# A change to a kernel

A Trainium2 kernel in raw Bass. Each change is traced through the code before it is run; then its result is given, and at the end why.

## The inputs

From the reference program:

~~~python
D_MODEL = 1024
BATCH = 1
SEQ = 512
DEPTH = 1
DEC_BATCH = 8
DEC_SEQ = 1
PAST_LEN = 2048
PAGE_SIZE = 128
ATT_HEADS = 8
ATT_HEAD_DIM = 64
ATT_WIDTH = ATT_HEADS * ATT_HEAD_DIM
MOBA_BLOCK = 256
MOBA_TOPK = 3
ATT_QUERY_CHUNK = 64
M_HEADS = 4
M_WIDTH = D_MODEL
M_V_DIM = M_WIDTH // M_HEADS
M_QK_DIM = M_V_DIM // 2
M_QK_WIDTH = M_HEADS * M_QK_DIM
M_CONV = 4
M_CHUNK = 64
NORM_EPS = 1e-6
NEG_SCORE = -1e30
COLUMN_WIDTHS = (ATT_WIDTH, ATT_WIDTH, ATT_WIDTH, ATT_WIDTH, 2 * M_QK_WIDTH, M_WIDTH, M_WIDTH, M_WIDTH,
                 2 * M_HEADS, D_MODEL, D_MODEL)
kernel_name = "moba_mlstm_gated_parallel_decoder_step"
F32 = jnp.float32
_drawn_inputs = setup_inputs
def setup_inputs(seed: int = 0) -> dict:
    key = jax.random.key(seed)
    ks = jax.random.split(key, 24)
    n_pages = PAST_LEN // PAGE_SIZE
    n_phys = (DEC_BATCH * n_pages * 5) // 4
    d_in = sum(COLUMN_WIDTHS)
    def nrm(k, shape, s=1.0):
        return s * jax.random.normal(k, shape, F32)
    page_table = jax.random.permutation(ks[0], n_phys)[:DEC_BATCH * n_pages]
    page_table = page_table.reshape(DEC_BATCH, n_pages).astype(jnp.int32)
    b_if = jnp.concatenate([nrm(ks[1], (DEPTH, M_HEADS), 0.1),
                            jnp.linspace(3.0, 6.0, M_HEADS, dtype=F32)[None] + nrm(ks[2], (DEPTH, M_HEADS), 0.1)],
                           axis=-1)
    return {
        "x_prompt": nrm(ks[3], (BATCH, SEQ, D_MODEL)),
        "x_sample": nrm(ks[4], (DEC_BATCH, DEC_SEQ, D_MODEL)),
        "cache_k": nrm(ks[5], (DEPTH, n_phys, PAGE_SIZE, ATT_HEADS, ATT_HEAD_DIM)),
        "cache_v": nrm(ks[6], (DEPTH, n_phys, PAGE_SIZE, ATT_HEADS, ATT_HEAD_DIM)),
        "state_C": nrm(ks[7], (DEPTH, DEC_BATCH, M_HEADS, M_V_DIM, M_QK_DIM)),
        "state_n": nrm(ks[8], (DEPTH, DEC_BATCH, M_HEADS, M_QK_DIM)),
        "state_m": nrm(ks[9], (DEPTH, DEC_BATCH, M_HEADS), 0.5),
        "state_conv": nrm(ks[10], (DEPTH, DEC_BATCH, M_CONV - 1, 2 * M_QK_WIDTH)),
        "page_table": page_table,
        "c_prompt": nrm(ks[11], (BATCH, D_MODEL)),
        "c_sample": nrm(ks[12], (DEC_BATCH, D_MODEL)),
        "w_ada": nrm(ks[13], (DEPTH, D_MODEL, 3 * D_MODEL), 0.5 * D_MODEL ** -0.5),
        "b_ada": nrm(ks[14], (DEPTH, 3 * D_MODEL), 0.02),
        "norm_g": 1.0 + nrm(ks[15], (DEPTH, D_MODEL), 0.05),
        "w_in": nrm(ks[16], (DEPTH, D_MODEL, d_in), D_MODEL ** -0.5),
        "b_if": b_if,
        "w_conv": nrm(ks[17], (DEPTH, M_CONV, 2 * M_QK_WIDTH), M_CONV ** -0.5),
        "b_conv": nrm(ks[18], (DEPTH, 2 * M_QK_WIDTH), 0.02),
        "m_norm_g": 1.0 + nrm(ks[19], (DEPTH, M_WIDTH), 0.05),
        "w_att": nrm(ks[20], (DEPTH, ATT_WIDTH, D_MODEL), ATT_WIDTH ** -0.5),
        "w_mlstm": nrm(ks[21], (DEPTH, M_WIDTH, D_MODEL), M_WIDTH ** -0.5),
        "w_out": nrm(ks[22], (DEPTH, D_MODEL, D_MODEL), D_MODEL ** -0.5),
        "final_g": 1.0 + nrm(ks[23], (D_MODEL,), 0.05),
    }
def setup_inputs(seed=0):
    import zlib
    import numpy as np
    out = dict(_drawn_inputs(seed))
    spreads = {}
    factors = {'cache_k': 8.0, 'cache_v': 8.0, 'm_norm_g': 8.0}
    for name, (base, spread) in spreads.items():
        noise = np.random.default_rng([zlib.crc32(name.encode()), seed]).standard_normal(out[name].shape)
        drawn = base * np.exp(spread * noise) if base else spread * noise
        out[name] = __import__('jax').numpy.asarray(drawn.astype(out[name].dtype))
    for name, factor in factors.items():
        out[name] = (out[name] * factor).astype(out[name].dtype)
    return out
~~~

## The kernel

This version passes the check below. Parts that the changes do not touch are left out, as marked.

~~~python
from contextlib import ExitStack
import concourse.bass as bass
from concourse import mybir
ALU = mybir.AluOpType
ACT = mybir.ActivationFunctionType
F32 = mybir.dt.float32
F32R = mybir.dt.float32r
I32 = mybir.dt.int32
AX = mybir.AxisListType.X
P = 128
D = 1024
KT = D // P
T = 512
TT = T // P
B = 8
NT = T + B
HALF = NT // 2
AH, DH = 8, 64
AW = AH * DH
PAIRS = AW // P
MH, MQ, MV = 4, 128, 256
# ... lines 22 to 27 left out
KSCALE = MQ ** -0.5
CQ, CK, CV, CZ = 0, 512, 1024, 1536
CMQK, CMV, CMO, CMZ = 2048, 3072, 4096, 5120
# ... lines 31 to 38 stand in the diff
V_G, V_MG, V_BC, V_WC, V_BA = 0, 8, 16, 24, 56
V_ROWS = V_BA + 24
class Chain:
    def __init__(self, eng, sem):
        self.eng, self.sem, self.base, self.k = eng, sem, 0, 0
    def __call__(self, ins):
        ins.then_inc(self.sem, 1)
# ... lines 46 to 50 left out
    def end(self, trips):
        assert self.k == self.per, (self.k, self.per)
        self.base, self.k = self.start + trips * self.per, 0
def decoder_step(nc, I, O):
# ... lines 55 to 58 left out
    w_att = I["w_att"][0].rearrange("(k p) n -> p k n", p=P)
    w_ml = I["w_mlstm"][0].rearrange("(k p) n -> p k n", p=P)
    w_out = I["w_out"][0].rearrange("(k p) n -> p k n", p=P)
    pages_k = I["cache_k"][0].rearrange("n t h d -> t n (h d)")
    pages_v = I["cache_v"][0].rearrange("n t h d -> t n (h d)")
    state_c = I["state_C"][0].rearrange("b h (u v) d -> v b (h u) d", v=P)
    new_c = O["C_s"][0].rearrange("b h (u v) d -> v b (h u) d", v=P)
    n_phys = I["cache_k"].shape[1]
    with ExitStack() as ctx:
# ... lines 68 to 70 left out
        def sem(name):
            assert name not in names
            names.add(name)
            return ctx.enter_context(nc.semaphore(name))
        ps = ctx.enter_context(nc.psum_tensor("ps", [P, 8, 512], F32))
        def zps(slot):
            return ps[:, 2 * slot:2 * slot + 2, 0:HALF]
        def halves(ap):
            return ap.rearrange("p (a n) -> p a n", a=2)
        ident = sb("ident", [P, P])
        ones = sb("ones", [P, P])
        cmask = sb("cmask", [P, P])
        upper = sb("upper", [P, P])
        rowsel = sb("rowsel", [B, B + 2, P])
# ... lines 85 to 92 left out
        hH = sb("hH", [P, KT, NT], F32R)
        hL = sb("hL", [P, KT, NT], F32R)
        hS = sb("hS", [P, KT, B])
        wraw = sb("wraw", [P, 4, KT, P])
        wH = sb("wH", [P, 2, KT, P], F32R)
        wL = sb("wL", [P, 2, KT, P], F32R)
        with nc.sbuf_tensor("sb_gated", [P, 6240], F32) as gated:
            pass
        ymT = gated[:, 0:4160].rearrange("p (k n) -> p k n", k=KT)
        yaT = gated[:, 4160:6240].rearrange("p (k n) -> p k n", k=PAIRS)
        uH = sb("uH", [P, KT, NT], F32R)
# ... lines 104 to 114 left out
        yaH = sb("yaH", [P, PAIRS, NT], F32R)
        yaL = sb("yaL", [P, PAIRS, NT], F32R)
        uL = sb("uL", [P, KT, NT], F32R)
        sb("arenaA_rest", [P, 10240 - 8320])
        arenaB = sb("arenaB", [P, 11900])
        used = [0]
        def work(n, shape=None, **kw):
            ap = arenaB[:, used[0]:used[0] + n]
            used[0] += n
            assert used[0] <= 11900, used
            return ap.rearrange(shape, **kw) if shape else ap
# ... lines 126 to 131 left out
        used[0] = 0
        qT = work(NT)
        kT = work(NT)
        vT = work(NT)
# ... lines 136 to 140 left out
        used[0] = 0
# ... lines 142 to 154 left out
        selm = work(P)[0:MH, :]
        used[0] = 0
        sga = work(KT * NT, "p (k n) -> p k n", k=KT)
        sgm = work(KT * NT, "p (k n) -> p k n", k=KT)
# ... lines 159 to 167 stand in the diff
        xN = work(TT * D, "p (j n) -> p j n", j=TT)
        yO = work(D)
        xs2 = work(D)[0:B, :]
        fg = work(D)
# ... lines 172 to 186 left out
        scr = sb("scr", [P, 1536])
# ... lines 188 to 202 left out
        cmpB = scr[0:B, 512:1024].rearrange("p (h n m) -> p h n m", h=AH, n=NBLK)
        pen = sb("pen", [B, AH * NBLK])
        pend = scr[0:B, 1024:1536].rearrange("p (b n) -> p b n", b=B)
        mxA = sb("mxA", [P, B * AH])
# ... lines 207 to 213 stand in the diff
        vS = sb("vS", [P, KT, B])
        wsc = sb("wsc", [P, TT])
        dl = sb("dl", [P, 4, TT])
        ssm = sb("ssm", [P, TT])
        kqN = sb("kqN", [B, 2 * AW])
# ... lines 219 to 222 left out
        abc = sb("abc", [P, B, 2 * MH])
        rbc = sb("rbc", [P, B, MH])
        dgS = sb("dgS", [B, B, 2 * MH])
        Cq = sb("Cq", [P, KT, B])
        sqS = sb("sqS", [P, KT, B])
        rmsS = sb("rmsS", [P, MH, B])
        ld_c, ld_vec, ld_small, ld_x, ld_xs = (sem(n) for n in ("ld_c", "ld_vec", "ld_small", "ld_x", "ld_xs"))
        ld_st, ld_n, ld_fin, ld_xo = (sem(n) for n in ("ld_st", "ld_n", "ld_fin", "ld_xo"))
# ... lines 231 to 233 left out
        ld_C = [sem(f"ld_C{i}") for i in range(2)]
        hi_done = sem("hi_done")
        lo_done = sem("lo_done")
        z_done = sem("z_done")
        z_free = sem("z_free")
# ... lines 239 to 252 left out
        sel_pe, sel_dve, sel_act = sem("sel_pe"), sem("sel_dve"), sem("sel_act")
        vsum_rdy, ys_mm, ys_ev, selm_rdy, mb_mm, w_exp, w_rdy, mlast_rdy, wsc_rdy = (
            sem(n) for n in ("vsum_rdy", "ys_mm", "ys_ev", "selm_rdy", "mb_mm", "w_exp", "w_rdy", "mlast_rdy", "wsc_rdy"))
        cv_rdy, sg_rdy, qk_rdy, st_mm, vt_mm, vt_ev, mpt_rdy, kt_mm, kw_rdy = (
            sem(n) for n in ("cv_rdy", "sg_rdy", "qk_rdy", "st_mm", "vt_mm", "vt_ev", "mpt_rdy", "kt_mm", "kw_rdy"))
        pv_mm, hn_ev, rs1_rdy, rs2_rdy, hn_rdy, cc_mm, c_ev, ht_mm, ym_done, v_one = (
            sem(n) for n in ("pv_mm", "hn_ev", "rs1_rdy", "rs2_rdy", "hn_rdy", "cc_mm", "c_ev", "ht_mm", "ym_done", "v_one"))
# ... lines 260 to 267 stand in the diff
            sem(n) for n in ("st_k", "st_v", "st_misc", "st_pre", "st_c", "st_C", "st_y"))
        dve_chain, act_chain, pool_chain = sem("dve_chain"), sem("act_chain"), sem("pool_chain")
# ... lines 270 to 272 left out
        def _(sp):
            def tile(j, n, src):
                sp.wait_ge(lo_done, n + 1)
                sp.dma_start(wraw[:, j % 4, 0:src.shape[1], :], src).then_inc(ld_w[j % 4], 16)
# ... lines 277 to 304 left out
            sp.wait_ge(ld_small, 64)
            def att_tile(j, t):
                return w_in[:, :, bass.ds(t * P + (CQ, CK, CV, CZ)[j], P)]
            def ml_tile(j, h):
                col, by = ((CMQK, MQ), (CMQK + MH * MQ, MQ), (CMV, MV), (CMV + P, MV), (CMO, MV), (CMO + P, MV),
                           (CMZ, MV), (CMZ + P, MV))[j]
# ... lines 311 to 320 stand in the diff
            def attention(t, following, tt_):
                n = T_ATT + 4 * t + 4
                tile(0, n, following(0, tt_))
# ... lines 324 to 343 left out
                    step(pages_v, s, 8 + s // 4 + 1, 4 * s)
# ... lines 345 to 371 stand in the diff
                    sp.dma_start(fg, I["final_g"].rearrange("(o n) -> o n", o=1).broadcast_to([P, D])).then_inc(ld_xo, 16)
            sp.wait_ge(y_rdy, TT + 1)
            sp.dma_start(O["y_p"].rearrange("o (j p) d -> p (o j) d", p=P), xN).then_inc(st_y, 16)
            sp.dma_start(O["y_s"].rearrange("b o d -> (b o) d"), xs2).then_inc(st_y, 16)
            sp.wait_ge(st_y, 32)
        @block.tensor
        def _(pe):
            mm = nc.tensor.matmul
            tr = nc.tensor.transpose
            def ztile(j, n, xH, xL, ks=KT, part_ready=None):
                pe.wait_ge(lo_done, n + 5)
                pe.wait_ge(z_free, n + 1)
                s = j % 2
                for k in range(ks):
                    if part_ready:
                        pe.wait_ge(part_ready, 2 + k + 1)
                    for w, xs_ in ((wH, (xH, xL)), (wL, (xH,))):
                        for x in xs_:
                            for a in range(2):
                                last = mm(ps[:, 2 * s + a, 0:HALF], w[:, s, k, :], x[:, k, a * HALF:(a + 1) * HALF],
                                          start=(k == 0 and w is wH and x is xH), stop=(k == ks - 1 and w is wL))
                last.then_inc(z_done, 1)
# ... lines 394 to 486 left out
            def attention(t, before):
# ... lines 488 to 496 left out
                    pv(1).then_inc(pv_done, 1)
# ... lines 498 to 508 stand in the diff
                for j in range(TT):
                    last = tr(ps[:, 7, j * P:(j + 1) * P], vT[:, j * P:(j + 1) * P], ident[:, :])
# ... lines 511 to 622 left out
            mm(ps[:, 4, 128:192], ones[0:B * AH, :], dg64[:, :], start=True, stop=True).then_inc(sel_pe, 1)
            ztile(5, T_ML + 5, hH, hL)
            pe.wait_ge(sel_dve, 7)
            mm(ps[:, 4, 256:320], ones[:, :], mxA[:, :], start=True, stop=True).then_inc(sel_pe, 1)
            pe.wait_ge(sel_act, 2)
            pe.wait_ge(sel_dve, 8)
# ... lines 629 to 634 stand in the diff
            pe.wait_ge(sam_dve, 1)
            mm(ps[:, 7, 0:64], ones[0:B, :], dgS[:, :, :].rearrange("p b n -> p (b n)"), start=True, stop=True)\
                .then_inc(sam_pe, 1)
# ... lines 638 to 673 stand in the diff
                for i in range(TT):
                    tr(ps[:, 4 + 2 * s, i * P:(i + 1) * P], oT[:, s, i * P:(i + 1) * P], ident[:, :])
                tr(ps[0:B, 5 + 2 * s, 0:P], oT[:, s, T:NT], ident[:, :]).then_inc(ot_mm, 1)
# ... lines 677 to 684 left out
        @block.scalar
# ... lines 686 to 695 stand in the diff
                    ins = f(halves(dst), zps(j % 2), func)
                ins.then_inc(z_free, 1)
            act.sem_inc(z_free, 2)
            act.sem_inc(pt_ev, 1)
            act.sem_inc(hn_ev, 1)
            act.sem_inc(c_ev, 1)
# ... lines 702 to 747 left out
            def weights(e, t):
                act.wait_ge(smx, 2 * t + e + 1)
                for q, b, c in ((3, 4, 0), (2, 5, 0), (0, 5, 384), (1, 6, 0)):
                    last = f(prA[:, e, q, 0:(q + 1) * P], ps[:, b, c:c + (q + 1) * P], ACT.Exp,
                             bias=nmx[:, e, q:q + 1], scale=SCALE, accum_out=rsum[:, e, q:q + 1])
                last.then_inc(sexp, 1)
# ... lines 754 to 764 left out
            def attention(t, before):
                n, quad = T_ATT + 4 * t, t
                high(2, n + 2, quad)
                leave(0, n, (qT, ACT.Copy))
                if before:
                    turned(1, t - 1)
# ... lines 771 to 783 stand in the diff
                f(vN, ps[:, 7, :].rearrange("p (j n) -> p j n", j=TT), ACT.Copy).then_inc(vn_ev, 1)
# ... lines 785 to 821 left out
            def sums_leave(h):
                act.wait_ge(ys_mm, h)
                f(yaS[:, :, bass.ds(2 * h - 2, 2)].rearrange("p c e -> p e c"),
                  ps[:, 6, 0:2 * PAIRS].rearrange("p (e c) -> p e c", e=2), ACT.Copy).then_inc(ys_ev, 1)
# ... lines 826 to 832 left out
            def mlstm(h, first):
                n, quad = T_ML + 8 * h, T_ML // 4 + 2 * h
# ... lines 835 to 872 left out
                f(cout[0:1, 2 * P:3 * P], ps[0:1, 7, 2 * P:3 * P], ACT.Copy).then_inc(c_ev, 1)
                act.wait_ge(c_ev, h + 2)
                act.dma_start(O["C_p"][0, 0].rearrange("h (u v) d -> v (h u) d", v=P)[:, bass.ds(2 * h, 2), :],
                              cout[:, 0:2 * P].rearrange("p (u d) -> p u d", u=2)).then_inc(st_c, 16)
                act.dma_start(O["n_p"][0, 0][bass.ds(h, 1), :], cout[0:1, 2 * P:3 * P]).then_inc(st_c, 16)
# ... lines 878 to 887 stand in the diff
            f(preN.rearrange("p (a n) -> p a n", a=2), ps[0:11, 4:6, :], ACT.Copy).then_inc(sam_act, 1)
# ... lines 889 to 926 stand in the diff
                if j < 6:
                    high(j + 2, n + 2, (n + 2) // 4)
                if j >= 2:
                    act.wait_ge(ot_mm, j - 1)
                else:
                    act.wait_ge(u_lo, 2 + KT)
# ... lines 933 to 945 left out
            act.wait_ge(st_C, 16 + 16 * B)
        @block.gpsimd
        def _(pool):
            chain = Chain(pool, pool_chain)
            tt = nc.gpsimd.tensor_tensor
            def fill(ap, value, pattern, mult, op, other, base=0):
# ... lines 952 to 960 stand in the diff
            pool.sem_inc(u_lo, 2)
            chain(fill(ident[:, :], 0.0, [[-1, P]], 1, ALU.not_equal, 1.0))
            nc.gpsimd.memset(ones[:, :], 1.0)
# ... lines 964 to 973 left out
            tt(wifL[:, :, :], wif[:, :, :], wifH[:, :, :].bitcast(F32), ALU.subtract).then_inc(if_lo, 1)
            for j in range(TT):
                pool.wait_ge(h_hi, j + 1)
                tok = slice(j * P, (j + 1) * P)
                tt(hL[:, :, tok], htmp[:, j % 2], hH[:, :, tok].bitcast(F32), ALU.subtract).then_inc(h_lo, 1)
# ... lines 979 to 985 stand in the diff
                four = page[:, s % 4, :].rearrange("p (g n) -> p g n", g=STEP_PAGES)
                tt(four, four, qbc[:, s // 4:s // 4 + 1, :].broadcast_to([P, STEP_PAGES, AW]), ALU.mult)\
                    .then_inc(pool_mult, 1)
            def attention(t, before):
# ... lines 990 to 1003 stand in the diff
            def causal_weights(h):
# ... lines 1005 to 1007 left out
            def value_step(s, h):
                pool.wait_ge(ld_page[s % 4], 64 * (8 + 2 * h + s // 4 + 1))
                heads = page[:, s % 4, :].rearrange("p (g n) -> p g n", n=DH)
# ... lines 1011 to 1034 stand in the diff
                n = T_ML + 8 * h
# ... lines 1036 to 1072 stand in the diff
            v = nc.vector
            tt = v.tensor_tensor
            def over(ap, n):
                return ap.unsqueeze(len(ap.shape)).broadcast_to(list(ap.shape) + [n])
            dve.sem_inc(ya_done, 1)
            dve.sem_inc(ym_done, 1)
# ... lines 1079 to 1155 left out
            def key_step(s, t):
                if s in (3, 5, 7):
                    dve.wait_ge(pool_mult, 3 * t + (s - 3) // 2 + 1)
                else:
                    dve.wait_ge(ld_page[s % 4], 64 * (2 * t + s // 4 + 1))
                    dve.wait_ge(qbc_rdy, 2 * t + s // 4 + 1)
                    four = page[:, s % 4, :].rearrange("p (g n) -> p g n", g=STEP_PAGES)
                    chain(tt(four, four, qbc[:, s // 4:s // 4 + 1, :].broadcast_to([P, STEP_PAGES, AW]), ALU.mult))
                v.tensor_reduce(score[:, bass.ds((8 * t + s) * 32, 32)],
                                page[:, s % 4, :].rearrange("p (g n) -> p g n", n=DH), AX, ALU.add)\
                    .then_inc(page_free[s % 4], 1)
            def next_selector(e, t):
                dve.wait_ge(qbc_mm, 2 * t + e + 1)
                v.tensor_copy(selc[0:B, e, :], rowsel[:, bass.ds(2 * t + e + 2, 1), :].rearrange("p o n -> p (o n)"))\
# ... lines 1170 to 1176 stand in the diff
                ya = yaT[:, bass.ds(t, 1), 0:T].rearrange("p o n -> p (o n)")
                tt(ya, ya, ps[:, 7, :], ALU.mult).then_inc(ya_done, 1)
            def attention(t, before):
                n = T_ATT + 4 * t
                if before:
                    finish(t - 1)
# ... lines 1183 to 1192 stand in the diff
                    v.tensor_copy(qkvS[:, i, bass.ds(t, 1), :].rearrange("p o n -> p (o n)"), src[:, T:NT])
                causal_max(1, t)
                next_selector(1, t)
                key_step(1, t)
            for e in range(2):
                v.tensor_copy(selc[0:B, e, :], rowsel[:, e, :]).then_inc(selc_rdy, 1)
# ... lines 1199 to 1204 left out
            def convolve(e, h):
# ... lines 1206 to 1215 left out
                last.then_inc(cv_rdy, 1)
                v.tensor_copy(preS[:, bass.ds(h + MH * e, 1), :].rearrange("p o n -> p (o n)"), pre[:, e, T:T + 11])
# ... lines 1218 to 1224 stand in the diff
            dve.wait_ge(sel_dve, 1)
            dve.sem_inc(sel_dve, 1)
            dve.wait_ge(st_k, 16 * (1 + PAIRS))
            dve.wait_ge(st_v, 16 * (1 + PAIRS))
# ... lines 1229 to 1390 left out
            chain(tt(tS[:, :, :], tS[:, :, :], yaS[:, :, :], ALU.add))
# ... lines 1392 to 1443 stand in the diff
            dve.wait_ge(ld_xo, 48)
# ... lines 1445 to 1484 left out
~~~

## The check

Each version is built for the chip and then run in the instruction-level simulator with its race detector on. The run must end, and the outputs must be finite and agree with the reference within bounds. A version can fail by a data race, a semaphore race, a deadlock, NaN or inf, wrong values, a read of memory that it has not written, or a refusal by the build. The simulator fills memory that was never written with NaN and refuses most reads of bytes that still belong to an earlier tile.

## Change 1, to the kernel above

~~~diff
--- before.py
+++ after.py
@@ -31,8 +31,9 @@
 CIF, CGA, CGM = 6144, 6152, 7176
 T_ATT, T_ML = 0, 16
 T_GATE = T_ML + 32
-T_COMB = T_GATE + 16
-T_OUT = T_COMB + 16
+T_WA = T_GATE + 16
+T_WM = T_WA + 8
+T_OUT = T_WM + 8
 T_ALL = T_OUT + 8
 STEP_PAGES = 4
 KV_SLOTS = 4
@@ -159,9 +160,6 @@
         cS = work(2 * D, "p (s n) -> p s n", s=2)
         cW = work(D)
         selg = work(2 * P, "p (s n) -> p s n", s=2)
-        used[0] = 2 * KT * NT
-        utmp = work(2 * NT, "p (s n) -> p s n", s=2)
-        uu = work(2 * NT, "p (s n) -> p s n", s=2)
         used[0] = 0
         oT = work(2 * NT, "p (s n) -> p s n", s=2)
         oS = work(2 * B, "p (s n) -> p s n", s=2)
@@ -207,7 +205,7 @@
         mx64 = sb("mx64", [B * AH, 1])
         dg64 = sb("dg64", [B * AH, B * AH])
         preS = sb("preS", [P, KT, 11])
-        preN = cS[0:11, 0, :]
+        preN = scr[0:11, 512:1536]
         stT = sb("stT", [P, KT, 3 * B])
         cvS = sb("cvS", [P, KT, B])
         cvT = sb("cvT", [P, KT, B])
@@ -260,8 +258,8 @@
         sam_pe, sam_dve, sam_act = sem("sam_pe"), sem("sam_dve"), sem("sam_act")
         selg_rdy, kq_mm, cw_rdy, c_used, kq_used, cnew_rdy = (
             sem(n) for n in ("selg_rdy", "kq_mm", "cw_rdy", "c_used", "kq_used", "cnew_rdy"))
-        fin_pe, fin_dve, fin_act, ya_hi, ym_hi, ya_lo, ym_lo = (
-            sem(n) for n in ("fin_pe", "fin_dve", "fin_act", "ya_hi", "ym_hi", "ya_lo", "ym_lo"))
+        fin_pe, fin_dve, fin_act, ya_rdy, ya_hi, ym_hi, ya_lo, ym_lo = (
+            sem(n) for n in ("fin_pe", "fin_dve", "fin_act", "ya_rdy", "ya_hi", "ym_hi", "ya_lo", "ym_lo"))
         uu_rdy, u_hi, u_lo, ot_act, ot_rdy, ot_mm, y_acc, y_sq, y_var, y_std, y_rdy = (
             sem(n) for n in ("uu_rdy", "u_hi", "u_lo", "ot_act", "ot_rdy", "ot_mm", "y_acc", "y_sq", "y_var", "y_std", "y_rdy"))
         st_k, st_v, st_misc, st_pre, st_c, st_C, st_y = (
@@ -311,10 +309,8 @@
                 return w_in[:, :, bass.ds(h * by + col, P)]
             def gate_tile(j, t):
                 return w_in[:, :, bass.ds(t * 2 * P + (j // 2) * P + (CGA, CGM)[j % 2], P)]
-            def comb_tile(j, t):
-                return (w_att, w_ml)[j % 2][:, :, bass.ds(t * 2 * P + (j // 2) * P, P)]
-            def out_tile(j, t):
-                return w_out[:, :, bass.ds(t * 4 * P + j * P, P)]
+            def four(w):
+                return lambda j, t: w[:, :, bass.ds(t * 4 * P + j * P, P)]
             for j in range(4):
                 tile(j, T_ATT + j, att_tile(j, 0))
             sp.wait_ge(ada_used, 7)
@@ -345,27 +341,30 @@
             with sp.Fori(0, MH - 2) as h:
                 mlstm(h + 1, ml_tile, h + 2)
             mlstm(MH - 1, gate_tile, 0)
-            def gates(t, following, tt_):
+            def states(e, t):
+                sp.wait_ge(c_used, 2 * t + e + 1)
+                sp.dma_start(cS[:, e].rearrange("p (u d) -> p u d", u=KT),
+                             state_c[:, bass.ds(2 * t + e, 1)].rearrange("v o u d -> v (o u) d")).then_inc(ld_C[e], 16)
+            for j in range(4):
+                tile(j, T_GATE + 4 + j, gate_tile(j, 1))
+                if j == 1:
+                    sp.wait_ge(ym_done, 1 + MH)
+                    sp.wait_ge(st_c, 16 * (2 * MH + 2))
+                    states(0, 0)
+            states(1, 0)
+            with sp.Fori(0, 2) as t:
                 for j in range(4):
-                    tile(j, T_GATE + 4 * t + 4 + j, following(j, tt_))
-                    if j % 2 == 0:
-                        e = j // 2
-                        sp.wait_ge(c_used, 2 * t + e + 1)
-                        sp.dma_start(cS[:, e].rearrange("p (u d) -> p u d", u=KT),
-                                     state_c[:, bass.ds(2 * t + e, 1)].rearrange("v o u d -> v (o u) d")
-                                     ).then_inc(ld_C[e], 16)
-            sp.wait_ge(ym_done, 1 + MH)
-            sp.wait_ge(st_pre, 32)
-            sp.wait_ge(st_c, 16 * (2 * MH + 2))
-            with sp.Fori(0, 3) as t:
-                gates(t, gate_tile, t + 1)
-            gates(3, comb_tile, 0)
-            with sp.Fori(0, 3) as t:
+                    tile(j, T_GATE + 4 * t + 8 + j, gate_tile(j, t + 2))
+                    if j % 2 == 1:
+                        states(j // 2, t + 1)
+            for j in range(4):
+                tile(j, T_WA + j, four(w_att)(j, 0))
+            for e in range(2):
+                states(e, 3)
+            for n, w in ((T_WA + 4, w_att), (T_WM, w_ml), (T_WM + 4, w_ml), (T_OUT, w_out), (T_OUT + 4, w_out)):
                 for j in range(4):
-                    tile(j, T_COMB + 4 * t + 4 + j, comb_tile(j, t + 1))
-            for j in range(8):
-                tile(j, T_OUT + j, out_tile(j % 4, j // 4))
-                if j == 3:
+                    tile(j, n + j, four(w)(j, 1 if n in (T_WA + 4, T_WM + 4, T_OUT + 4) else 0))
+                if n == T_OUT:
                     sp.wait_ge(uu_rdy, KT)
                     sp.dma_start(xN, x_p.rearrange("(j p) d -> p j d", p=P)).then_inc(ld_xo, 16)
                     sp.dma_start(xs2, x_s).then_inc(ld_xo, 16)
@@ -498,11 +497,11 @@
                 pe.wait_ge(z_free, n + 4)
                 pe.wait_ge(qbc_rdy, 2 * t + 1)
                 qk(0)
+                ztile(2, n + 2, hH, hL)
                 pe.wait_ge(ya_done, t + 1)
                 for j in range(TT):
                     last = tr(ps[:, 7, j * P:(j + 1) * P], kT[:, j * P:(j + 1) * P], ident[:, :])
                 last.then_inc(kn_mm, 1)
-                ztile(2, n + 2, hH, hL)
                 ztile(3, n + 3, hH, hL)
                 pe.wait_ge(kn_ev, t + 1)
                 pe.wait_ge(z_free, n + 5)
@@ -629,6 +628,8 @@
             mlstm(0, True)
             with pe.Fori(0, MH - 1) as h:
                 mlstm(h + 1, False)
+            ztile(0, T_GATE, hH, hL)
+            ztile(1, T_GATE + 1, hH, hL)
             page_sums(MH)
             pe.wait_ge(c_ev, 1 + MH)
             pe.wait_ge(ym_done, 1 + MH)
@@ -638,36 +639,44 @@
             for k in range(KT):
                 last = tr(ps[0:11, 4 + k // 4, (k % 4) * P:(k % 4 + 1) * P], preS[:, k, :], ident[:, :])
             last.then_inc(sam_pe, 1)
+            ztile(2, T_GATE + 2, hH, hL)
             pe.wait_ge(sam_dve, 3)
             pe.wait_ge(sam_act, 2)
             for k in range(KT):
                 last = tr(ps[0:B, 4 + k // 4, (k % 4) * P:(k % 4 + 1) * P], cvS[:, (k + 4) % KT, :], ident[:, :])
             last.then_inc(sam_pe, 1)
+            ztile(3, T_GATE + 3, hH, hL)
             pe.wait_ge(sam_dve, 4)
             mm(ps[:, 7, 64:96], ones[0:B, :], dgS[:, :, 0:MH], start=True, stop=True).then_inc(sam_pe, 1)
             pe.wait_ge(sam_dve, 5)
             pe.wait_ge(sam_act, 3)
-            with pe.Fori(0, 4) as t:
-                n = T_GATE + 4 * t
+            pe.wait_ge(ys_ev, MH)
+            def key_query(e, t):
+                pe.wait_ge(selg_rdy, 2 * t + e + 1)
+                pe.wait_ge(kq_used, 2 * t + e + 1)
+                for a in range(2):
+                    last = mm(ps[:, 4 + 2 * e + a, :], selg[0:B, e, :], kqN[:, a * AW:(a + 1) * AW],
+                              start=True, stop=True)
+                last.then_inc(kq_mm, 1)
+            with pe.Fori(0, 3) as t:
+                n = T_GATE + 4 * t + 4
                 for e in range(2):
-                    pe.wait_ge(selg_rdy, 2 * t + e + 1)
-                    pe.wait_ge(kq_used, 2 * t + e + 1)
-                    for a in range(2):
-                        last = mm(ps[:, 4 + 2 * e + a, :], selg[0:B, e, :], kqN[:, a * AW:(a + 1) * AW],
-                                  start=True, stop=True)
-                    last.then_inc(kq_mm, 1)
+                    key_query(e, t)
                     ztile(0, n + 2 * e, hH, hL)
                     ztile(1, n + 2 * e + 1, hH, hL)
-            pe.wait_ge(fin_dve, 1)
-            mm(ps[:, 4, 0:64], ones[:, :], sqS[:, :, :].rearrange("p k b -> p (k b)"), start=True, stop=True)\
-                .then_inc(fin_pe, 1)
             pe.wait_ge(ya_lo, 1)
-            pe.wait_ge(ym_lo, 1)
-            with pe.Fori(0, 4) as t:
-                n = T_COMB + 4 * t
-                for c in range(2):
-                    ztile(0, n + 2 * c, yaH, yaL, PAIRS)
-                    ztile(1, n + 2 * c + 1, hH, hL)
+            for j in range(8):
+                if j in (0, 2):
+                    key_query(j // 2, 3)
+                ztile(j, T_WA + j, yaH, yaL, PAIRS)
+                if j == 6:
+                    pe.wait_ge(fin_dve, 1)
+                    mm(ps[:, 4, 0:64], ones[:, :], sqS[:, :, :].rearrange("p k b -> p (k b)"), start=True, stop=True)\
+                        .then_inc(fin_pe, 1)
+            pe.wait_ge(ym_lo, 3)
+            with pe.Fori(0, 2) as t:
+                for j in range(4):
+                    ztile(j, T_WM + 4 * t + j, hH, hL)
             def out_turn(s, j):
                 pe.wait_ge(ot_rdy, j + 1)
                 pe.wait_ge(y_acc, j + 1)
@@ -686,10 +695,10 @@
         def _(act):
             chain = Chain(act, act_chain)
             f = nc.scalar.activation
-            def high(j, n, quad):
+            def high(j, n, quad, ks=KT):
                 act.wait_ge(ld_w[j % 4], 16 * (quad + 1))
                 act.wait_ge(z_done, n + 1)
-                f(wH[:, j % 2], wraw[:, j % 4], ACT.Copy).then_inc(hi_done, 1)
+                f(wH[:, j % 2, 0:ks], wraw[:, j % 4, 0:ks], ACT.Copy).then_inc(hi_done, 1)
             def leave(j, n, *dests):
                 act.wait_ge(z_done, n + 3)
                 for dst, func in dests:
@@ -771,13 +780,13 @@
                 leave(1, n + 1, (kT, ACT.Copy))
                 copy_out(0, t, before)
                 high(3, n + 3, quad)
+                weights(0, t)
+                leave(0, n + 2, (vT, ACT.Copy))
                 act.wait_ge(kn_mm, t + 1)
                 act.wait_ge(st_k, 16 * t + 16)
                 f(kN, ps[:, 7, :].rearrange("p (j n) -> p j n", j=TT), ACT.Copy).then_inc(kn_ev, 1)
                 act.wait_ge(kn_ev, t + 1)
                 act.dma_start(rows_out(O["k_p"], t), kN).then_inc(st_k, 16)
-                weights(0, t)
-                leave(0, n + 2, (vT, ACT.Copy))
                 high(0, n + 4, quad + 1)
                 act.wait_ge(vn_mm, t + 1)
                 act.wait_ge(st_v, 16 * t + 16)
@@ -878,10 +887,17 @@
             mlstm(0, True)
             with act.Fori(0, MH - 1) as h:
                 mlstm(h + 1, False)
-            sums_leave(MH)
             act.dma_start(O["conv_s"][0, :, 0:2, :], I["state_conv"][0, :, 1:3, :]).then_inc(st_misc, 16)
+            def gate_leave(j, t):
+                leave(j, T_GATE + 4 * t + j, ((sga, sgm)[j % 2][:, bass.ds(2 * t + j // 2, 1), :]
+                                              .rearrange("p o n -> p (o n)"), ACT.Sigmoid))
             act.wait_ge(ym_done, 1 + MH)
             act.wait_ge(st_c, 32 * MH + 32)
+            high(2, T_GATE + 2, T_GATE // 4)
+            gate_leave(0, 0)
+            high(3, T_GATE + 3, T_GATE // 4)
+            gate_leave(1, 0)
+            sums_leave(MH)
             act.wait_ge(sam_dve, 2)
             f(cvS[:, :, :], cvS[:, :, :], ACT.Silu).then_inc(sam_act, 1)
             act.wait_ge(sam_pe, 2)
@@ -889,38 +905,48 @@
             act.wait_ge(sam_act, 2)
             act.dma_start(O["conv_p"][0, 0], preN[0:3, :]).then_inc(st_pre, 16)
             act.dma_start(O["conv_s"][0, :, 2, :], preN[3:11, :]).then_inc(st_pre, 16)
+            high(0, T_GATE + 4, T_GATE // 4 + 1)
+            gate_leave(2, 0)
             act.wait_ge(sam_pe, 3)
             act.wait_ge(st_misc, 16 * 5)
             f(kqN[:, :].rearrange("p (a n) -> p a n", a=2), ps[0:B, 4:6, :], ACT.Copy).then_inc(sam_act, 1)
+            high(1, T_GATE + 5, T_GATE // 4 + 1)
+            gate_leave(3, 0)
             act.wait_ge(sam_dve, 4)
             act.dma_start(O["n_s"][0], nN).then_inc(st_misc, 16)
-            with act.Fori(0, 4) as t:
-                n, quad = T_GATE + 4 * t, T_GATE // 4 + t
+            act.wait_ge(ya_rdy, 1)
+            f(yaH[:, :, :], yaT, ACT.Copy).then_inc(ya_hi, 1)
+            def states_out(e, t):
+                act.wait_ge(cnew_rdy, 2 * t + e + 1)
+                act.dma_start(new_c[:, bass.ds(2 * t + e, 1)].rearrange("v o u d -> v (o u) d"),
+                              cW.rearrange("p (u d) -> p u d", u=KT)).then_inc(st_C, 16)
+            with act.Fori(0, 3) as i:
+                n, quad = T_GATE + 4 * i + 4, T_GATE // 4 + i + 1
                 for j in range(4):
                     high((j + 2) % 4, n + j + 2, quad + (j + 2) // 4)
-                    leave(j, n + j, ((sga, sgm)[j % 2][:, bass.ds(2 * t + j // 2, 1), :].rearrange("p o n -> p (o n)"),
-                                     ACT.Sigmoid))
+                    gate_leave(j, i + 1)
                     if j % 2 == 1:
-                        act.wait_ge(cnew_rdy, 2 * t + j // 2 + 1)
-                        act.dma_start(new_c[:, bass.ds(2 * t + j // 2, 1)].rearrange("v o u d -> v (o u) d"),
-                                      cW.rearrange("p (u d) -> p u d", u=KT)).then_inc(st_C, 16)
-            act.wait_ge(fin_dve, 2)
-            f(rmsS[:, :, :], rmsS[:, :, :], ACT.Sqrt).then_inc(fin_act, 1)
-            act.wait_ge(fin_dve, 3)
-            f(yaH[:, :, :], yaT, ACT.Copy).then_inc(ya_hi, 1)
-            act.wait_ge(z_done, 2 + T_COMB)
-            f(hH[:, :, :], ymT, ACT.Copy).then_inc(ym_hi, 1)
-            act.wait_ge(ym_lo, 1)
-            act.wait_ge(ya_lo, 1)
-            with act.Fori(0, 4) as t:
-                n, quad = T_COMB + 4 * t, T_COMB // 4 + t
+                        states_out(j // 2, i)
+            for j in range(8):
+                if j == 2:
+                    act.wait_ge(z_done, 2 + T_WA)
+                    f(hH[:, :, 0:T], ymT[:, :, 0:T], ACT.Copy).then_inc(ym_hi, 1)
+                if j in (2, 4):
+                    states_out(j // 2 - 1, 3)
+                if j == 6:
+                    act.wait_ge(fin_dve, 2)
+                    f(rmsS[:, :, :], rmsS[:, :, :], ACT.Sqrt).then_inc(fin_act, 1)
+                    act.wait_ge(fin_dve, 3)
+                    f(hH[:, :, T:NT], ymT[:, :, T:NT], ACT.Copy).then_inc(ym_hi, 1)
+                high(j + 2, T_WA + j + 2, (T_WA + j + 2) // 4, PAIRS if j < 6 else KT)
+            with act.Fori(0, 2) as t:
+                n, quad = T_WM + 4 * t, T_WM // 4 + t
                 for j in range(4):
                     high((j + 2) % 4, n + j + 2, quad + (j + 2) // 4)
-                    if j % 2 == 1:
-                        c = j // 2
-                        act.wait_ge(uu_rdy, 2 * t + c + 1)
-                        f(uH[:, bass.ds(2 * t + c, 1), :].rearrange("p o n -> p (o n)"), uu[:, c, :], ACT.Copy)\
-                            .then_inc(u_hi, 1)
+                    act.wait_ge(uu_rdy, 4 * t + j + 1)
+                    act.wait_ge(ym_lo, 3)
+                    c = bass.ds(4 * t + j, 1)
+                    f(uH[:, c, :], sgm[:, c, :], ACT.Copy).then_inc(u_hi, 1)
             act.wait_ge(uu_rdy, KT)
             for j in range(8):
                 n = T_OUT + j
@@ -952,9 +978,10 @@
                 chain(nc.gpsimd.memset(ap, value))
                 return nc.gpsimd.affine_select(out=ap, in_=ap, compare_op=op, fill=other, base=base, pattern=pattern,
                                                channel_multiplier=mult)
-            def low(j, n, quad):
+            def low(j, n, ks=KT):
                 pool.wait_ge(hi_done, n + 1)
-                tt(wL[:, j % 2], wraw[:, j % 4], wH[:, j % 2].bitcast(F32), ALU.subtract).then_inc(lo_done, 1)
+                tt(wL[:, j % 2, 0:ks], wraw[:, j % 4, 0:ks], wH[:, j % 2, 0:ks].bitcast(F32), ALU.subtract)\
+                    .then_inc(lo_done, 1)
             pool.sem_inc(lo_done, 4)
             for slot in range(KV_SLOTS):
                 pool.sem_inc(page_free[slot], 1)
@@ -979,7 +1006,7 @@
             pool.wait_ge(h_hi, TT + 1)
             tt(hL[:, :, T:NT], hS[:, :, :], hH[:, :, T:NT].bitcast(F32), ALU.subtract).then_inc(h_lo, 1)
             for n in range(2):
-                low(n, n, 0)
+                low(n, n)
             def key_step(s, t):
                 pool.wait_ge(ld_page[s % 4], 64 * (2 * t + s // 4 + 1))
                 pool.wait_ge(qbc_rdy, 2 * t + s // 4 + 1)
@@ -990,14 +1017,14 @@
                 n = T_ATT + 4 * t
                 if before:
                     key_step(3, t - 1)
-                low(2, n + 2, 0)
+                low(2, n + 2)
                 if before:
                     key_step(5, t - 1)
-                low(3, n + 3, 0)
+                low(3, n + 3)
                 if before:
                     key_step(7, t - 1)
-                low(0, n + 4, 0)
-                low(1, n + 5, 0)
+                low(0, n + 4)
+                low(1, n + 5)
             attention(0, False)
             with pool.Fori(0, PAIRS - 1) as t:
                 attention(t + 1, True)
@@ -1011,24 +1038,24 @@
                 tt(heads, heads, score[:, bass.ds((8 * h + s) * 32, 32)].unsqueeze(2).broadcast_to([P, 32, DH]),
                    ALU.mult).then_inc(pool_mult, 1)
             key_step(3, PAIRS - 1)
-            low(2, T_ML + 2, 0)
+            low(2, T_ML + 2)
             key_step(5, PAIRS - 1)
-            low(3, T_ML + 3, 0)
+            low(3, T_ML + 3)
             key_step(7, PAIRS - 1)
             pool.wait_ge(ya_done, 1 + PAIRS)
             nc.gpsimd.memset(v1[:, :, MV:MV + 1], 1.0).then_inc(v_one, 1)
             nc.gpsimd.memset(pre[:, :, 0:3], 0.0).then_inc(v_one, 1)
             for j in range(3):
-                low(j, T_ML + 4 + j, 0)
+                low(j, T_ML + 4 + j)
             pool.wait_ge(w_exp, 1)
-            low(3, T_ML + 7, 0)
+            low(3, T_ML + 7)
             causal_weights(0)
             pool.wait_ge(sel_dve, 8)
             value_step(1, 0)
             value_step(3, 0)
-            low(0, T_ML + 8, 0)
+            low(0, T_ML + 8)
             value_step(5, 0)
-            low(1, T_ML + 9, 0)
+            low(1, T_ML + 9)
             value_step(7, 0)
             with pool.Fori(0, MH - 1) as i:
                 h = i + 1
@@ -1036,37 +1063,46 @@
                 for j in range(8):
                     if j == 2:
                         pool.wait_ge(w_exp, h + 1)
-                    low((j + 2) % 4, n + j + 2, 0)
+                    low((j + 2) % 4, n + j + 2)
                     if j == 2:
                         causal_weights(h)
                     if j % 2 == 1:
                         value_step(j, h)
-            pool.wait_ge(sam_dve, 5)
-            with pool.Fori(0, 4) as t:
-                n = T_GATE + 4 * t
-                for e in range(2):
-                    low(2, n + 2 * e + 2, 0) if e == 0 else low(0, n + 4, 0)
-                    low(3, n + 2 * e + 3, 0) if e == 0 else low(1, n + 5, 0)
-                    pool.wait_ge(ld_C[e], 16 * t + 16)
-                    pool.wait_ge(st_C, 32 * t + 16 * e + 16)
-                    pool.wait_ge(c_used, 2 * t + e + 2)
-                    tt(cW.rearrange("p (h n) -> p h n", h=MH), cS[:, e].rearrange("p (h n) -> p h n", h=MH),
-                       abc[:, bass.ds(2 * t + e, 1), 0:MH].rearrange("p o h -> p (o h)").unsqueeze(2)
-                       .broadcast_to([P, MH, 2 * MQ]), ALU.mult).then_inc(cw_rdy, 1)
+            for j in range(4):
+                low((j + 2) % 4, T_GATE + j + 2)
             pool.wait_ge(ya_hi, 1)
             tt(yaL[:, :, :], yaT, yaH[:, :, :].bitcast(F32), ALU.subtract).then_inc(ya_lo, 1)
-            with pool.Fori(0, 4) as t:
-                n = T_COMB + 4 * t
+            pool.wait_ge(sam_dve, 5)
+            def decayed_state(e, t):
+                pool.wait_ge(ld_C[e], 16 * t + 16)
+                pool.wait_ge(st_C, 32 * t + 16 * e + 16)
+                pool.wait_ge(c_used, 2 * t + e + 2)
+                tt(cW.rearrange("p (h n) -> p h n", h=MH), cS[:, e].rearrange("p (h n) -> p h n", h=MH),
+                   abc[:, bass.ds(2 * t + e, 1), 0:MH].rearrange("p o h -> p (o h)").unsqueeze(2)
+                   .broadcast_to([P, MH, 2 * MQ]), ALU.mult).then_inc(cw_rdy, 1)
+            with pool.Fori(0, 3) as t:
+                n = T_GATE + 4 * t + 4
+                for e in range(2):
+                    decayed_state(e, t)
+                    low(2 + 2 * e, n + 2 * e + 2)
+                    low(3 + 2 * e, n + 2 * e + 3)
+            decayed_state(0, 3)
+            for j in range(8):
+                if j == 2:
+                    decayed_state(1, 3)
+                if j == 4:
+                    pool.wait_ge(ym_hi, 1)
+                    tt(hL[:, 0:4, 0:T], ymT[:, 0:4, 0:T], hH[:, 0:4, 0:T].bitcast(F32), ALU.subtract).then_inc(ym_lo, 1)
+                low(j + 2, T_WA + j + 2, PAIRS if j < 6 else KT)
+            with pool.Fori(0, 2) as t:
+                n = T_WM + 4 * t
                 for j in range(4):
-                    low((j + 2) % 4, n + j + 2, 0)
-                    if j % 2 == 1:
-                        c = j // 2
-                        pool.wait_ge(u_hi, 2 * t + c + 1)
-                        tt(uL[:, bass.ds(2 * t + c, 1), :].rearrange("p o n -> p (o n)"), uu[:, c, :],
-                           uH[:, bass.ds(2 * t + c, 1), :].rearrange("p o n -> p (o n)").bitcast(F32),
-                           ALU.subtract).then_inc(u_lo, 1)
+                    low((j + 2) % 4, n + j + 2)
+                    pool.wait_ge(u_hi, 4 * t + j + 1)
+                    c = bass.ds(4 * t + j, 1)
+                    tt(uL[:, c, :], sgm[:, c, :], uH[:, c, :].bitcast(F32), ALU.subtract).then_inc(u_lo, 1)
             for j in range(6):
-                low(j + 2, T_OUT + j + 2, 0)
+                low(j + 2, T_OUT + j + 2)
         @block.vector
         def _(dve):
             chain = Chain(dve, dve_chain)
@@ -1170,7 +1206,7 @@
                     .then_inc(selc_rdy, 1)
             def finish(t):
                 normalise(1, t)
-                for s in (2, 3, 4, 5):
+                for s in (2, 3, 4):
                     key_step(s, t)
                 dve.wait_ge(z_free, T_ATT + 4 * t + 6)
                 dve.wait_ge(pv_done, t + 1)
@@ -1183,10 +1219,11 @@
                 next_selector(0, t)
                 causal_max(0, t)
                 if before:
-                    key_step(6, t - 1)
+                    key_step(5, t - 1)
+                    key_step(7, t - 1)
                 normalise(0, t)
                 if before:
-                    key_step(7, t - 1)
+                    key_step(6, t - 1)
                 key_step(0, t)
                 for i, src, at in ((0, qT, 3), (1, kT, 4), (2, vT, 5)):
                     dve.wait_ge(z_free, n + at)
@@ -1218,7 +1255,7 @@
             dve.wait_ge(ya_done, 1 + PAIRS)
             v.tensor_copy(selm, rowsel[0:MH, 0, :]).then_inc(selm_rdy, 1)
             tt(tS[:, :, :], qkvS[:, 0], qkvS[:, 1], ALU.mult).then_inc(sel_dve, 1)
-            for s in (6, 7):
+            for s in (5, 6, 7):
                 key_step(s, PAIRS - 1)
             for slot in range(KV_SLOTS):
                 dve.wait_ge(page_free[slot], 1 + 2 * PAIRS)
@@ -1392,52 +1429,67 @@
             chain(tt(yaT[:, :, T:NT], yaT[:, :, T:NT], tS[:, :, :], ALU.mult))
             for e in range(2):
                 v.tensor_copy(selg[0:B, e, :], rowsel[:, e, :]).then_inc(selg_rdy, 1)
-            with dve.Fori(0, 4) as t:
+            dve.sem_inc(ya_rdy, 1)
+            def new_state(e, t):
+                dve.wait_ge(kq_mm, 2 * t + e + 1)
+                v.tensor_copy(selg[0:B, e, :], rowsel[:, bass.ds(2 * t + e + 2, 1), :]
+                              .rearrange("p o n -> p (o n)")).then_inc(selg_rdy, 1)
+                dve.wait_ge(cw_rdy, 2 * t + e + 1)
+                four = cS[:, e].rearrange("p (h u n) -> p h u n", h=MH, u=2)
+                key = ps[:, 4 + 2 * e, :].rearrange("p (h n) -> p h n", h=MH).unsqueeze(2)
+                query = ps[:, 5 + 2 * e, :].rearrange("p (h n) -> p h n", h=MH).unsqueeze(2)
+                val = vS[:, :, bass.ds(2 * t + e, 1)].rearrange("p (h u) o -> p h (u o)", u=2)
+                chain(tt(four, key.broadcast_to([P, MH, 2, MQ]), over(val, MQ), ALU.mult))
+                tt(cW, cW, cS[:, e], ALU.add).then_inc(cnew_rdy, 1)
+                dve.wait_ge(cnew_rdy, 2 * t + e + 1)
+                tt(four, cW.rearrange("p (h u n) -> p h u n", h=MH, u=2), query.broadcast_to([P, MH, 2, MQ]),
+                   ALU.mult).then_inc(kq_used, 1)
+                dve.wait_ge(kq_used, 2 * t + e + 3)
+                v.tensor_reduce(Cq[:, :, bass.ds(2 * t + e, 1)].rearrange("p k o -> p (k o)"),
+                                cS[:, e].rearrange("p (k n) -> p k n", k=KT), AX, ALU.add).then_inc(c_used, 1)
+            def halved(ap, c):
+                return ap[:, bass.ds(c, 1), :].rearrange("p o (a n) -> p (o a) n", a=2)
+            def attention_leaves(c):
+                dve.wait_ge(z_done, T_WA + c + 3)
+                tt(halved(sga, c), zps(c % 2), halved(sga, c), ALU.mult).then_inc(z_free, 1)
+            with dve.Fori(0, 3) as t:
                 chain.loop(t, 2 * 1)
-                for e in range(2):
-                    dve.wait_ge(kq_mm, 2 * t + e + 1)
-                    v.tensor_copy(selg[0:B, e, :], rowsel[:, bass.ds(2 * t + e + 2, 1), :]
-                                  .rearrange("p o n -> p (o n)")).then_inc(selg_rdy, 1)
-                    dve.wait_ge(cw_rdy, 2 * t + e + 1)
-                    four = cS[:, e].rearrange("p (h u n) -> p h u n", h=MH, u=2)
-                    key = ps[:, 4 + 2 * e, :].rearrange("p (h n) -> p h n", h=MH).unsqueeze(2)
-                    query = ps[:, 5 + 2 * e, :].rearrange("p (h n) -> p h n", h=MH).unsqueeze(2)
-                    val = vS[:, :, bass.ds(2 * t + e, 1)].rearrange("p (h u) o -> p h (u o)", u=2)
-                    chain(tt(four, key.broadcast_to([P, MH, 2, MQ]), over(val, MQ), ALU.mult))
-                    tt(cW, cW, cS[:, e], ALU.add).then_inc(cnew_rdy, 1)
-                    dve.wait_ge(cnew_rdy, 2 * t + e + 1)
-                    tt(four, cW.rearrange("p (h u n) -> p h u n", h=MH, u=2), query.broadcast_to([P, MH, 2, MQ]),
-                       ALU.mult).then_inc(kq_used, 1)
-                    dve.wait_ge(kq_used, 2 * t + e + 3)
-                    v.tensor_reduce(Cq[:, :, bass.ds(2 * t + e, 1)].rearrange("p k o -> p (k o)"),
-                                    cS[:, e].rearrange("p (k n) -> p k n", k=KT), AX, ALU.add).then_inc(c_used, 1)
-            chain.end(4)
+                new_state(0, t)
+                new_state(1, t)
+            chain.end(3)
+            dve.wait_ge(z_free, 2 + T_WA)
+            new_state(0, 3)
+            attention_leaves(0)
+            attention_leaves(1)
+            new_state(1, 3)
+            for c in range(2, 5):
+                attention_leaves(c)
             dve.wait_ge(c_used, 2 + B)
             C4 = Cq[:, :, :].rearrange("p (h u) b -> p h u b", u=2)
             chain(tt(C4, C4, rbc[:, :, :].rearrange("p b h -> p h b").unsqueeze(2).broadcast_to([P, MH, 2, B]), ALU.mult))
             tt(sqS[:, :, :], Cq[:, :, :], Cq[:, :, :], ALU.mult).then_inc(fin_dve, 1)
+            attention_leaves(5)
+            dve.wait_ge(ym_hi, 1)
+            tt(hL[:, 4:KT, 0:T], ymT[:, 4:KT, 0:T], hH[:, 4:KT, 0:T].bitcast(F32), ALU.subtract).then_inc(ym_lo, 1)
             dve.wait_ge(fin_pe, 1)
             chain(v.tensor_reduce(rmsS[:, :, :], ps[:, 4, 0:64].rearrange("p (h u b) -> p h b u", u=2, b=B), AX, ALU.add))
             v.tensor_scalar(rmsS[:, :, :], rmsS[:, :, :], 1.0 / MV, EPS, ALU.mult, ALU.add).then_inc(fin_dve, 1)
+            attention_leaves(6)
             dve.wait_ge(fin_act, 1)
             chain(v.reciprocal(rmsS[:, :, :], rmsS[:, :, :]))
             chain(tt(C4, C4, rmsS[:, :, :].unsqueeze(2).broadcast_to([P, MH, 2, B]), ALU.mult))
             tt(ymT[:, :, T:NT], ymT[:, :, T:NT], Cq[:, :, :], ALU.mult).then_inc(fin_dve, 1)
-            dve.wait_ge(ym_hi, 1)
-            tt(hL[:, :, :], ymT, hH[:, :, :].bitcast(F32), ALU.subtract).then_inc(ym_lo, 1)
-            dve.wait_ge(st_C, 16 + 16 * B)
-            with dve.Fori(0, 4) as t:
-                n = T_COMB + 4 * t
-                for c in range(2):
-                    ga = sga[:, bass.ds(2 * t + c, 1), :].rearrange("p o (a n) -> p (o a) n", a=2)
-                    gm = sgm[:, bass.ds(2 * t + c, 1), :].rearrange("p o (a n) -> p (o a) n", a=2)
-                    dve.wait_ge(u_lo, 2 * t + c + 1)
-                    dve.wait_ge(z_done, n + 2 * c + 3)
-                    tt(halves(utmp[:, c, :]), zps(0), ga, ALU.mult).then_inc(z_free, 1)
-                    dve.wait_ge(z_done, n + 2 * c + 4)
-                    tt(halves(uu[:, c, :]), zps(1), gm, ALU.mult).then_inc(z_free, 1)
-                    dve.wait_ge(z_free, n + 2 * c + 4)
-                    tt(uu[:, c, :], uu[:, c, :], utmp[:, c, :], ALU.add).then_inc(uu_rdy, 1)
+            attention_leaves(7)
+            dve.wait_ge(ym_hi, 2)
+            tt(hL[:, :, T:NT], ymT[:, :, T:NT], hH[:, :, T:NT].bitcast(F32), ALU.subtract).then_inc(ym_lo, 1)
+            with dve.Fori(0, 2) as t:
+                for j in range(4):
+                    c = 4 * t + j
+                    dve.wait_ge(z_done, c + (T_WM + 3))
+                    tt(halved(sgm, c), zps(j % 2), halved(sgm, c), ALU.mult).then_inc(z_free, 1)
+                    dve.wait_ge(z_free, c + (T_WM + 3))
+                    tt(sgm[:, bass.ds(c, 1), :], sgm[:, bass.ds(c, 1), :], sga[:, bass.ds(c, 1), :], ALU.add)\
+                        .then_inc(uu_rdy, 1)
             def gated_sample(j):
                 dve.wait_ge(ot_act, j + 1)
                 tt(oT[:, j % 2, T:NT], oS[:, j % 2, :], modT[:, 16 + j, 0:B], ALU.mult).then_inc(ot_rdy, 1)
~~~

### Trace

1. Hunks in order.
- Constants: T_COMB splits into T_WA and T_WM, 8 tiles each.
- Arena: `utmp`, `uu` are removed; `preN` moves from `cS` to `scr[0:11, 512:1536]`; `ya_rdy` is added.
- SP: the tile lambda `four`; `states` loads of `cS` spread over the gate tiles; the closing loop over w_att, w_ml, w_out with the `xN`, `xs2`, `fg` loads at `n == T_OUT`.
- PE: kT transposes after `ztile(2)`; four gate tiles among the sample matmuls; `key_query`; w_att tiles and then w_ml tiles.
- ACT: `high` takes `ks`; `weights(0, t)` is earlier; gate leaves are earlier; `hH` is copied in two parts; `uH` is copied from `sgm`.
- Pool: `low` takes `ks`; `decayed_state`; `uL` is computed from `sgm`.
- DVE: key steps 5, 6, 7 reordered; `new_state`; `attention_leaves` in place in `sga`; the combination in place in `sgm`.

2. Tile numbering. T_GATE = 48, T_WA = 64, T_WM = 72, T_OUT = 80, T_ALL = 88, the same total as before. All stages start on multiples of 4, so `quad` still matches `ld_w`. SP loads gate tiles 52..55, then 56..63 (two trips), then 64..67, then 68..87. Every tile is loaded once.

3. Pool and ACT tile order. Pool lows: 50..53 straight, three trips covering 54..65, then 66..73, then 74..81, then 82..87. ACT highs in the gate loop end at 48+12+5 = 65 and the next is 66. Tiles 64 and 65 are converted with KT = 8 although only rows 0:4 are loaded; rows 4:8 hold finite bytes of gate tiles 60 and 61, and `ztile(..., PAIRS)` does not read them. This closes.

4. Does the state pipeline wait in a ring? `states(e, t)` needs `c_used` at 2t+e+1; the final `wait_ge(c_used, 2 + B)` shows a head start of 2. `states(0, 1)` follows tile 57, which needs low 53, done before Pool's loop. `states(1, 1)` follows tile 59, which needs low 55, done in trip 0 before `decayed_state(1, 1)`. `states(0, 3)` follows tile 67, which needs low 63, done in trip 2. In the tail, `decayed_state(1, 3)` needs st_C 128, from `states_out(0, 3)` at ACT j = 2, which needs cnew_rdy 7 from `new_state(0, 3)`. That needs only `key_query(0, 3)` and `decayed_state(0, 3)`. No ring.

5. Do the w_att tiles deadlock against the norm? PE j = 6 issues tile 70 and then waits `fin_dve` 1. DVE gives it after `attention_leaves(4)` and `c_used` 10. DVE then does leave 5, waits `ym_hi` 1 (ACT j = 2) and `fin_pe` 1. ACT j = 6 waits `fin_dve` 2 and 3; DVE's `fin_act` wait is between them, and ACT gives `fin_act` there. PE then waits `ym_lo` 3: one from Pool (k 0:4), two from DVE (k 4:8 and the tail columns). It closes, and all waits on `ym_lo` ask for the total of 3, so two producers are harmless.

6. Attention reorder. Pool's `key_step(7, t-1)` follows `low(3, n+3)`, which needs `high(3, n+3)`, which needs ztile n+1 finished. DVE asks for steps 5 and 7 before `normalise(0, t)`, and nothing in that Pool path needs `normalise(0, t)`. `weights(0, t)` needs `smx` from `causal_max(0, t)`, issued earlier on DVE. The bank 7 transposes still wait on `ya_done`. Closed on the printed lines.

7. `preN` in `scr`. It must leave `cS`, since `states(0, 0)` now loads early. The width is 1024, as before, and 512+1024 = 1536 fits. Other users of `scr` in the sample stage are left out, so this step decides nothing.

8. Early sigmoid writes. `gate_leave(0, 0)` writes arenaB 0:520 after `ym_done` 1+MH and st_c 160, the same guards as before. Page sums after that use lines that are left out.

9. New storage of the combination. `sga` is arenaB 0..4160 and `sgm` 4160..8320. DVE writes `sgm[:, c]`; ACT reads it:
`f(uH[:, c, :], sgm[:, c, :], ACT.Copy).then_inc(u_hi, 1)`; Pool reads it:
`tt(uL[:, c, :], sgm[:, c, :], uH[:, c, :].bitcast(F32), ALU.subtract)`.
Formerly the reads were of `uu`, placed from 2*KT*NT = 8320 upward, past `utmp`.

10. What else lies at 4160..8320? After `used[0] = 0`: oT 0..1040, oS 1040..1056, xN 1056..5152, yO 5152..6176, xs2 6176..7200 on partitions 0:8, fg 7200..8224. `sgm` slices: c = 5 at 6760..7280, c = 6 at 7280..7800, c = 7 at 7800..8320. So `fg` lies over parts of c = 5 and 7, and all of c = 6. Is the DMA into `fg` held until those slices have been read?

11. SP's guards. The loads follow tile(3, T_OUT+3) and `sp.wait_ge(uu_rdy, KT)`. The tile waits lo_done ≥ 84; with a start of 4, that is low 79 done. Pool reaches low 79 = T_WM+4+1+2 at t = 1, j = 1, before its subtract of c = 5. Thus Pool's reads of c = 0..4 precede it in Pool's queue, but those of c = 5, 6, 7 follow it.

12. `uu_rdy` 8 is DVE's final add on c = 7. ACT's copy of `sgm[:, 7]` waits on that very value, `act.wait_ge(uu_rdy, 4 * t + j + 1)` with t = 1, j = 3. ACT and SP are released by one increment. Pool's subtract of c = 7 comes later still, after `u_hi` 8. SP has no wait on `u_hi` or `u_lo` before `sp.dma_start(fg, ...)`.

13. Could the two DMAs issued ahead of `fg` delay it enough? Delay is not ordering; the Trainium skill's DMA page says the ordering an author has is the completion semaphore, and there is no wait between them. xs2 also overlaps c = 5 at 6760..7200. The write of `fg` at 7800..8224 is unordered with the ACT and Pool reads of `sgm[:, 7]`. `xN` over c = 0 and 1 is ordered: Pool's low 79 follows those subtracts on its strict-FIFO path, and each subtract waited for ACT's `u_hi`.

14. Remaining place: `uH` over `gated`. `gated` is released before `uH` is allocated, so `ymT` may share its bytes. ACT's `wait_ge(ym_lo, 3)` stands before the `uH` write, which covers all subtracts reading `ymT`. Closed.

15. Weighing. The `scr` reuse is undecided. The `fg` and `xs2` loads against `sgm` are unordered on every schedule, on printed lines alone, and nothing traced earlier stops the run. If the loads landed early the values would also be wrong, but a race detector meets the unordered access itself. The forecast is a data race on arenaB 6760..8224.

Verdict before the run: it fails with a data race (chance of passing: 4 in 100).

### Result

The version failed with a data race.

~~~text
RaceCondition: Single-core race (core 0)
WRITE(sb_arenaB) without proper synchronization with prior op READ(sb_arenaB) which is Pool instruction #158, but this WRITE is only synchronized with Pool instructions through #157. The current op is SDMA packets on HWDGE queue of SP (qSPDynamicHW) engines 0,1,2,3,4,5,6,7 (#371 on engine 0).
Prior Instruction I-7365 :  PL TensorTensor out=[dt.float32r@sb_uL_set:R[Pool_tmp_7378][[4160, 128], [1, 520]]] in=[dt.float32@sb_arenaB_set:R[Pool_tmp_7372][[11900, 128], [1, 520]], dt.float32@sb_uH_set:R[Pool_tmp_7376][[4160, 128], [1, 520]]] op=AluOpType.subtract  update:S[u_lo]++1
Current Instruction I-3059 :  SP DMACopy out=[dt.float32@sb_arenaB_set+6176:[[11900, 8], [1, 1024]]] in=[dt.float32@in_x_sample_set:[[1024, 8], [1, 1024]]] queue=qSPDynamicHW mode=Copy oob_is_err=True cce_op=AluOpType.bypass single_packet=False ant_dge_precooked=True  update:S[ld_xo]+=16
~~~

## Trying a fix

Steps 11 to 13 found it. I-3059 at offset 6176 is the xs2 load; Pool #157 fits low 79, and #158 (I-7365) the subtract of c = 5 that follows it. SP must await all eight subtracts: `u_lo` at 2 + KT, before the first load.

~~~diff
--- before.py
+++ after.py
@@ -366,5 +366,5 @@
                     tile(j, n + j, four(w)(j, 1 if n in (T_WA + 4, T_WM + 4, T_OUT + 4) else 0))
                 if n == T_OUT:
-                    sp.wait_ge(uu_rdy, KT)
+                    sp.wait_ge(u_lo, 2 + KT)
                     sp.dma_start(xN, x_p.rearrange("(j p) d -> p j d", p=P)).then_inc(ld_xo, 16)
                     sp.dma_start(xs2, x_s).then_inc(ld_xo, 16)
~~~

`u_lo` starts at 2 and Pool adds 8, so 10 covers every subtract and, through `u_hi` and `uu_rdy`, ACT's copies and DVE's adds before `xN`, `xs2` and `fg` land. No ring: the last subtract follows low 81, and SP loads tile 81 before the wait. The left-out sample stage's use of `scr` remains a risk, but `preN`'s store reads precede later `st_C` completions on ACT's queue. A pass is likely. Chance of passing: 87 in 100.

The patched version passed the check.

The pass shows that the new wait closes the reported race and that no further fault stops the run; the patched version was not run on a chip. It cures the fault. "before the first load" is stricter than necessary: with the old `uu_rdy` wait `xN` was already ordered, over `sga` by that wait and over `sgm` as step 13 shows. `xs2` ends at 7200, inside c = 5, and needs `u_lo` at 8; only `fg` needs 10. `xN` gives up its overlap with the last subtracts. `fg` is mended too.

## Why change 1 failed

A load over bytes must be ordered after every read of them, and a count of their producer does not count those reads. Before the change `uu`, at 9360..10400, lay above `fg`, which ends at 8224; placement alone made `uu_rdy` enough. A chip is exposed too: no wait holds the `xs2` load back until the subtract of c = 5 has read its operand, so `uL` could take bytes of `x_sample`; such corruption was not run.

The trace in hindsight. Steps 11 to 13 decided it. One statement is false. Step 4 says `new_state(0, 3)` "needs only `key_query(0, 3)` and `decayed_state(0, 3)`"; DVE first meets `dve.wait_ge(z_free, 2 + T_WA)`, the value 66, which ACT's gate leaves through tile 63 supply, so the conclusion of no ring stands. Step 8's "the same guards as before" is incomplete: the two waits it names remain, but the first gate leave formerly also stood behind `sums_leave(MH)` and ACT's waits on `sam_dve`, `sam_pe` and `st_misc`. What those waits guarded rests partly on left-out lines; the passing run shows only that the check meets no fault without them. Step 7 rested on left-out users of `scr`; the patched version keeps that placement and passes, so the doubt closes for the check.

To carry over. When an intermediate moves in place into a region that a later load overwrites, recheck that load's guard: the load must be ordered after every use of the bytes, by its own wait or through other waits and queue order, and a count of the value's production alone does not show that.
